# A change to a kernel

A Trainium2 kernel in raw Bass. Each change is traced through the code before it is run; then its result is given, and at the end why.

## The inputs

From the reference program:

~~~python
D_MODEL = 1024
BATCH = 1
SEQ = 256
DEPTH = 2
HEAD_DIM = 64
N_SB_HEADS = 8
N_MOBA_HEADS = 8
N_ATT_HEADS = N_SB_HEADS + N_MOBA_HEADS
ATT_W = N_ATT_HEADS * HEAD_DIM
SB_QBLOCK = 128
MOBA_BLOCK = 256
MOBA_TOPK = 3
MOBA_QBLOCK = 32
N_RET_HEADS = 4
RET_DK = D_MODEL // N_RET_HEADS
RET_DV = 2 * RET_DK
RET_QK_W = N_RET_HEADS * RET_DK
RET_V_W = N_RET_HEADS * RET_DV
RET_CHUNK = 128
D_FF = -(-8 * D_MODEL // 768) * 256
ROPE_THETA = 10000.0
NORM_EPS = 1e-6
GN_EPS = 1e-5
NEG = -1e30
N_EVEN = (DEPTH + 1) // 2
N_ODD = DEPTH // 2
CONV_WIDTH = 512
CONV_GROUPS = 8
CONV_K = 3
MLA_HEADS = 8
MLA_Q_LORA = 256
MLA_KV_LORA = 128
MLA_NOPE = 64
MLA_ROPE = 32
MLA_V = 64
MLA_QK = MLA_NOPE + MLA_ROPE
DIL_PATTERNS = ((128, 1), (512, 4), (2048, 16))
DIL_GROUPS = len(DIL_PATTERNS)
DIL_HEADS = 8
DIL_HEAD_DIM = 64
DIL_WIDTH = DIL_HEADS * DIL_HEAD_DIM
N_BRANCH = 3
Q_BLOCK = 128
EPS = 1e-6
SPLIT_POINTS = tuple(int(v) for v in np.cumsum(SPLIT_SIZES)[:-1])
def setup_inputs(seed=0):
    out = dict(first_inputs(seed))
    for name, value in second_inputs(seed + 1).items():
        if name != "x":
            out[name + "_2"] = value
    return out
def setup_inputs(seed=0):
    import zlib
    import numpy as np
    out = dict(_drawn_inputs(seed))
    spreads = {}
    factors = {'norm_g_2': 2.719,
     'b_gate_2': 2.784,
     'conv_b_2': 6.39,
     'q_a_norm_g_2': 8.0,
     'kv_a_norm_g_2': 8.0,
     'mla_q_norm_g_2': 8.0,
     'mla_k_norm_g_2': 8.0,
     'dil_q_norm_g_2': 8.0,
     'dil_k_norm_g_2': 8.0}
    for name, (base, spread) in spreads.items():
        noise = np.random.default_rng([zlib.crc32(name.encode()), seed]).standard_normal(out[name].shape)
        drawn = base * np.exp(spread * noise) if base else spread * noise
        out[name] = jnp.asarray(drawn.astype(out[name].dtype))
    for name, factor in factors.items():
        out[name] = (out[name] * factor).astype(out[name].dtype)
    return out
~~~

## The kernel

This version passes the check below. Parts that the changes do not touch are left out, as marked.

~~~python
from contextlib import ExitStack
import numpy as np
import concourse.bass as bass
from concourse import mybir
D = 1024
T = 256
P = 128
KT = D // P
HD = 64
D_FF = 2816
FT = D_FF // P
EPS = 1e-6
GN_EPS = 1e-5
MASKED = 1e30
LAYERS2 = 2
B_QKV = 0
B_ATT_O = B_QKV + 24
B_FFN0 = B_ATT_O + 8
B_DOWN0 = B_FFN0 + 2 * FT
B_RET = B_DOWN0 + FT
B_RET_O = B_RET + 48
B_FFN1 = B_RET_O + 16
B_DOWN1 = B_FFN1 + 2 * FT
B_HYB = B_DOWN1 + FT
HYB_BLOCKS = 88 + 12 + 8
N_BLOCKS = B_HYB + LAYERS2 * HYB_BLOCKS
G_QKV = 0
G_ATT_O = 24
G_FFN0 = G_ATT_O + 8
G_DOWN0 = G_FFN0 + 2 * FT
G_RET = G_DOWN0 + 8
G_RET_O = G_RET + 48
G_FFN1 = G_RET_O + 8
G_DOWN1 = G_FFN1 + 2 * FT
G_HYB = G_DOWN1 + 8
HYB_TILES = 88 + 24 + 8
G_END = G_HYB + LAYERS2 * HYB_TILES
assert B_HYB % 4 == 0 and HYB_BLOCKS % 4 == 0 and G_HYB % 4 == 0 and HYB_TILES % 4 == 0
C_G0 = 0
C_FINAL = C_G0 + 32
C_RETGN = C_FINAL + 8
C_ADAB = C_RETGN + 16
C_HYB = C_ADAB + 96
L_NORM = 0
L_BGATE = 8
L_CONVW = L_BGATE + 24
L_CONVB = L_CONVW + 12
L_QA = L_CONVB + 4
L_KVA = L_QA + 2
L_DQ = L_KVA + 1
L_DK = L_DQ + 3
LC = L_DK + 3
N_COLS = C_HYB + LAYERS2 * LC
H_BZ, H_DQ, H_DV, H_CZ, H_A = 4, 8, 32, 44, 48
H_MERGE = 64
H_WO = 100
DIL = (1, 4, 16)
N_BACK = (128, 128, 128)
ORDER = (1, 0, 2)
SLOPES = [2.0 ** (-8.0 * (n + 1) / 24) for n in range(24)]
HYB_S = 4 + 4 + 8 + 24
HYB_T = 2 + 1 + 24 + 8 + 8 + 16
HYB_O = 8
ATT_S = ["m0", "m1", "m2", "m3", "z0", "z1", "m4", "m5", "z2", "z3", "m6", "m7", "z4", "z5", "z6", "z7",
         "c0", "c1", "c2", "c3", "c4", "c5", "c6", "c7"]
L1_S = len(ATT_S)
L1_T = 8 + 4
L1_O = 8
BESIDE = [[] for _ in range(18)]
for _n in range(H_MERGE - H_CZ):
    BESIDE[0 if _n < 3 else _n - 2 if _n < 12 else _n - 3].append(H_CZ + _n)
TAKEN = [BESIDE[0][:1], BESIDE[0][1:]] + BESIDE[1:17]
ADA_SLOTS = 5
# ... lines 74 to 81 stand in the diff
DIST = (slice(0, 512), slice(512, 768), slice(768, 1024))
PLACES = [((slice(0, T), slice(0, T)), (slice(T, 2 * T), slice(512, 768))),
          ((slice(0, P), slice(T, 384)), (slice(P, T), slice(768, 896))),
          ((slice(0, P), slice(384, 512)), (slice(P, T), slice(896, 1024)))]
def spans(i):
    return (slice(0, 512), slice(512, 1024)) if i >= 8 else (slice(0, P), slice(P, 384))
def even_odd(ap):
    return ap.rearrange("p (i two) -> p two i", two=2)
def score_uses(i):
    return 8 + min(i + 1, 8) + 3 * max(0, i - 7)
class Ring:
    def __init__(self, slots, base=0):
        self.slots, self.base, self.n = slots, base, 0
    def next(self):
        n = self.n
        self.n += 1
        freed = self.base + (n - self.slots + 1 if n >= self.slots else 0)
        return n % self.slots, freed, self.base + n + 1
class Chain:
    def __init__(self, eng, sem):
        self.eng, self.sem, self.n = eng, sem, 0
    def add(self, ins):
        ins.then_inc(self.sem, 1)
        self.n += 1
        return self.n
    def wait(self, n=None):
        self.eng.wait_ge(self.sem, self.n if n is None else n)
    def link(self, ins):
        self.add(ins)
        self.wait()
    def restart(self):
        self.eng.sem_clear(self.sem)
        self.n = 0
def build(nc, a, out):
    fp32 = mybir.dt.float32
    f32r = mybir.dt.float32r
    ALU = mybir.AluOpType
    ACT = mybir.ActivationFunctionType
    AX = mybir.AxisListType.X
    LNEXP = "natural_log_exp_and_others"
    ctx = ExitStack()
    with ctx:
        def sb(name, shape, dt=fp32, stack=ctx):
            return stack.enter_context(nc.sbuf_tensor(name, shape, dt))
        def sem(name):
            return ctx.enter_context(nc.semaphore(name))
        x = sb("x", [P, KT, T])
        sq = sb("sq", [P, KT, T])
        hb = sb("hb", [P, 24])
        slopes = sb("slopes", [P, 24])
        h = sb("h", [P, KT, 2 * T], f32r)
        silc = sb("silc", [P, 2 * 8])
        raw = sb("raw", [P, 4, 1024])
        whi = sb("whi", [P, 4, 1024], f32r)
        wlo = sb("wlo", [P, 4, 1024], f32r)
        rstd = sb("rstd", [P, T])
        cols = sb("cols", [P, N_COLS])
        lcol = sb("lcol", [P, LC])
        nq = sb("nq", [P, 3])
        mod = sb("mod", [P, 96])
        modA = sb("modA", [P, 8])
        ident = sb("ident", [P, P])
        ones = sb("ones", [P, P])
        mark = sb("mark", [P, HYB_S])
        cmask = sb("cmask", [P, 384])
        G = ctx.enter_context(nc.psum_tensor("G", [P, 2, 512], fp32))
        S = ctx.enter_context(nc.psum_tensor("S", [P, 3, 512], fp32))
        Tp = ctx.enter_context(nc.psum_tensor("Tp", [P, 2, 512], fp32))
        O = ctx.enter_context(nc.psum_tensor("O", [P, 512], fp32))
        first = ExitStack()
        sb("gap_first", [P, 8], stack=first)
        aw = sb("aw", [P, ADA_SLOTS, 1024], stack=first)
        cs = sb("cs", [P, 1024], stack=first)
        silcb = sb("silcb", [P, 8, 32], stack=first)
        att = ExitStack()
        sqk = sb("sqk", [P, 8, T], stack=att)
        mqk = sb("mqk", [P, 8, T], stack=att)
        mro = sb("mro", [P, 8, T], stack=att)
        rtmp = sb("rtmp", [P, 2, T], stack=att)
        vtok = sb("vtok", [P, 2, 1024], stack=att)
# ... lines 162 to 219 left out
        at = sb("at", [P, 4, T], stack=second)
# ... lines 221 to 322 left out
        def _(sp_):
# ... lines 324 to 348 left out
        def _(pool):
# ... lines 350 to 370 left out
        def _(pe):
            def run(b, g, n_out, k_of, moving, b4=0, g4=0, each_k=None, half=None):
                t = 0
                for m in range(n_out):
# ... lines 375 to 377 left out
                    for k in range(k_of):
# ... lines 379 to 392 left out
                        elif half is not None and k == k_of - 1:
# ... lines 394 to 422 left out
            def run_tokens(b, g, j, b4=0, g4=0, by_parity=False):
                for jj, tt in {0: ((0, 0), (0, 1)), 1: ((1, 0), (1, 1)), 2: ((2, 0),), 3: ((3, 0), (2, 1), (3, 1))}[j]:
# ... lines 425 to 443 left out
                    elif jj == 3:
# ... lines 445 to 480 left out
            def keep_busy(n, bank):
                for _ in range(n):
# ... lines 483 to 506 left out
            def ada_cols(half, vec):
# ... lines 508 to 510 left out
                elif vec:
# ... lines 512 to 519 left out
            def use_s():
                slot, freed, _ = s_ring.next()
# ... lines 522 to 524 left out
            def use_t():
                slot, freed, _ = t_ring.next()
# ... lines 527 to 529 left out
            def pv_head(odd, parts, ready, bank=None):
                to = O if bank is None else bank
                if not odd and bank is None:
                    _, freed, _ = o_ring.next()
# ... lines 534 to 537 left out
                for n, (v0, v1, p_) in enumerate(parts):
# ... lines 539 to 610 left out
            for b in range(24):
# ... lines 612 to 624 left out
                elif b >= 4:
# ... lines 626 to 682 left out
            for b in range(48):
                if b == 0:
                    run_two(B_RET, G_RET, 16)
                elif b // 16 == 1:
                    run_tokens(B_RET + b // 4 * 4, G_RET + b // 4 * 4, b % 4)
                elif b > 1:
                    run(B_RET + b, G_RET + b, 1, 8, of_h)
                if b in RET_PARTS:
                    for hh, part in RET_PARTS[b]:
                        if part == 0:
                            ret_scores(hh)
                        elif part == 1:
                            ret_out(hh)
                        elif part == 3:
# ... lines 697 to 701 left out
            for l in range(LAYERS2):
# ... lines 703 to 707 left out
                def use_s():
                    slot, freed, _ = s_ring.next()
                    pe.wait_ge(s_free, freed)
                    return slot
                def use_t():
                    slot, freed, _ = t_ring.next()
                    pe.wait_ge(t_free, freed)
                    return slot
                def to_keys(src, at_cols):
                    slot = use_t()
                    for j, c in enumerate(at_cols):
# ... lines 719 to 825 left out
                def pair_outs(p):
                    _, freed, _ = o_ring.next()
# ... lines 828 to 831 left out
                    for grp in range(1 if last < 8 else 3):
                        for kt in range(2):
                            for e in range(2):
# ... lines 835 to 839 left out
                                elif grp == 0:
# ... lines 841 to 885 left out
        def _(act):
# ... lines 887 to 909 left out
            def evac_t(dst, n=384, scale=1.0):
                slot, _, done = t_ring.next()
# ... lines 912 to 947 left out
            def softplus_part(g2):
                z2 = zs[:, 2 * g2:2 * g2 + 2, :]
                s2 = sp[:, 2 * g2:2 * g2 + 2, :]
                act.wait_ge(s_free, ATT_S.index(f"z{2 * g2 + 1}") + 1)
# ... lines 952 to 954 left out
            def sb_weights(hh):
                act.wait_ge(s_free, ATT_S.index(f"c{hh}") + 1)
# ... lines 957 to 960 left out
            def moba_exps(i):
                act.wait_ge(s_free, ATT_S.index(f"m{i}") + 1)
# ... lines 963 to 975 left out
                    hi(b + 4)
                    return
                if b < 8:
                    dst, scale = mqk[:, b, :], -HD ** -0.5 if b < 4 else 1.0
                else:
                    dst, scale = sqk[:, (b - 12) // 2 + 4 * (b % 2), :], 1.0 if b % 2 else HD ** -0.5
                act.activation(dst, first_tile(b) if b < 4 else gslot(b), ACT.Copy, scale=scale)\
                   .then_inc(slot_free[b % 4], 1)
                hi(b + 4)
            for b in range(25):
                if b in (15, 17, 19, 21):
                    o_split((b - 15) // 2)
                if 13 <= b <= 20:
                    evac_t(pt[:, (b - 13) % 2, :])
                if b >= 1:
                    qkv_tile(b - 1)
                if 12 <= b < 20:
                    moba_exps(b - 12)
                if b in (16, 18, 20, 22):
                    softplus_part(b // 2 - 8)
                if b == 23:
                    for hh in range(4):
                        sb_weights(hh)
            o_split(4)
            for hh in range(4, 8):
                sb_weights(hh)
            for p in range(5, 8):
                o_split(p)
            def x_squares(b, n_blocks, g, ends, last=False):
                for bb in range(n_blocks):
                    if bb == 2:
                        act.preload_act_table_set(LNEXP)
                    for m in range(8):
                        if ends[m] == bb:
                            if m < 7 and not last:
                                hi(b + bb + 4)
                            act.wait_ge(slot_free[(g + m) % 4], taken(g + m))
                            square_x(m)
                    if bb not in ends or last:
                        if not (last and bb >= n_blocks - 4):
                            hi(b + bb + 4)
            one_each = list(range(8))
            two_each = [2 * m + 1 for m in range(8)]
            of_down = [-(-FT * (m + 1) // 8) - 1 for m in range(8)]
            x_squares(B_ATT_O, 8, G_ATT_O, one_each)
            def ffn(b, g):
                with act.Fori(0, FT // 2) as i:
                    for q in range(2):
                        gg = g + 2 * q
                        act.wait_ge(blk_done, b + 2 * q + 1 + 4 * i)
                        act.activation(sg[:, q, :], gslot(gg), ACT.Silu).then_inc(slot_free[gg % 4], 1)
                        hi(b + 2 * q + 4, i)
                        hi(b + 2 * q + 5, i)
                        act.wait_ge(slot_free[(gg + 1) % 4], taken(gg + 1) + i)
                        act.activation(ah[:, i * 2 + q, 0:T], af[:, q, :], ACT.Copy).then_inc(ah_hi, 1)
            root(1)
            norm_hi(8, 8, 24)
            hi(B_FFN0 + 3)
            ffn(B_FFN0, G_FFN0)
            x_squares(B_DOWN0, FT, G_DOWN0, of_down)
            root(2)
            norm_hi(16, 16, 48)
            hi(B_RET + 3)
            act.dma_start(rcos[:, :], a["rcos"]).then_inc(in_ret, 16)
            act.dma_start(rsin[:, :], a["rsin"]).then_inc(in_ret, 16)
            act.dma_start(dec[:, :, :], a["dec"]).then_inc(in_ret, 16)
            def ret_part(hh, part):
                if part == 1:
                    out4 = S[:, 1:3, :].rearrange("p b (m t) -> p (b m) t", m=2)
                    act.wait_ge(r_o, hh + 1)
                    if hh == 0:
                        act.wait_ge(rope_ready, 4)
                    act.activation(sq[:, 4:8, :], out4, ACT.Square).then_inc(r_sq, 1)
                    if hh:
                        act.wait_ge(r_lo, hh)
                    act.activation(sq[:, 0:4, :], out4, ACT.Copy).then_inc(r_of, 1)
                elif part == 3:
                    slot, _, done = t_ring.next()
                    act.preload_act_table_set(LNEXP)
                    act.wait_ge(t_done, done)
# ... lines 1056 to 1061 stand in the diff
                g = G_RET + b
                if b // 16 == 1 and b % 4 == 2:
                    act.wait_ge(tok_done, 2 + b // 4 - 3)
                    evac_tokens(g - 2, rv[:, :, (b - 18) * P:(b - 14) * P], 0, vsum[:, b // 4 - 4, :, :])
                act.wait_ge(blk_done, B_RET + b + 1)
                if b < 16:
                    act.activation(rqk[:, b, :], gslot(g), ACT.Copy, scale=1.0 if b < 8 else 256 ** -0.5)\
                       .then_inc(slot_free[g % 4], 1)
                elif b < 32:
                    if b % 4 == 3:
                        evac_tokens(g - 3, rv[:, :, (b - 19) * P:(b - 15) * P], 1, vsum[:, b // 4 - 4, :, :])
                else:
                    act.activation(rg[:, b - 32, :], gslot(g), ACT.Silu).then_inc(slot_free[g % 4], 1)
                hi(B_RET + b + 4)
                for hh, part in RET_PARTS.get(b, ()):
                    ret_part(hh, part)
            x_squares(B_RET_O, 16, G_RET_O, two_each)
            root(3)
            norm_hi(24, 24, 72)
            hi(B_FFN1 + 3)
            ffn(B_FFN1, G_FFN1)
            def entry_tile(l, m, g, r4):
                act.wait_ge(slot_free[g % 4], taken(g) + r4)
                if l == 0 and m == 0:
                    act.wait_ge(gain0_ready, 1)
                act.activation(u[:, m, 0:T], x[:, m, :], ACT.Identity, scale=entry_gain(l, m)).then_inc(u_hi, 1)
                square_x(m)
                if l == 0:
                    act.activation(sqf[:, m, :], x[:, m, :], ACT.Square, scale=cols[:, C_FINAL + m:C_FINAL + m + 1])\
                       .then_inc(sqf_ready, 1)
            for bb in range(FT):
                if bb == 2:
                    act.preload_act_table_set(LNEXP)
                if bb < FT - 1:
                    hi(B_DOWN1 + bb + 4)
                for m in range(8):
                    if of_down[m] == bb:
                        entry_tile(0, m, G_DOWN1 + m, 0)
            hi(B_DOWN1 + FT + 3)
            for l in range(LAYERS2):
                b4, g4 = l * (HYB_BLOCKS // 4), l * (HYB_TILES // 4)
                t_ring = Ring(2, L1_T + l * HYB_T)
                s_base = L1_S + l * HYB_S
                def wait_t():
                    slot, _, done = t_ring.next()
                    act.wait_ge(t_done, done)
                    return slot
                def next_hi(j):
                    if j + 4 < HYB_BLOCKS:
                        hi(B_HYB + j + 4, b4)
                def done(j):
                    act.wait_ge(blk_done, B_HYB + j + 1 + 4 * b4)
                def freed(ins, j):
                    ins.then_inc(slot_free[(G_HYB + j) % 4], 1)
                def raw_out(j):
                    done(j)
                    dst = cF[:, j, :] if j < 3 else kpT if j == 3 else bz[:, j - 4, :]
                    src = gslot(G_HYB + j)
                    freed(act.activation(dst, src[0:32, :] if j == 3 else src, ACT.Copy), j)
                def norm_tiles(ks):
                    for k in ks:
                        act.wait_ge(t_ready, 32 + l * 8 + k + 1)
                        act.activation(h[:, k, 0:T], sq[:, k, :], ACT.Copy).then_inc(hi_ready, 1)
                raw_out(0)
                raw_out(1)
                act.wait_ge(ss_done, 5 + l)
                if l == 0:
                    chain.link(act.activation(at[:, 2, :], S[:, 2, 0:T], ACT.Ln, bias=EPS, scale=1.0 / D))
                    act.activation(at[:, 3, :], at[:, 2, :], ACT.Exp, scale=-1.0).then_inc(ra_ready, 1)
                    act.activation(ra[:, :], at[:, 2, :], ACT.Exp, scale=-0.5).then_inc(ra_ready, 1)
                    next_hi(0)
                    act.wait_ge(mf_ready, 1)
                    chain.link(act.activation(at[:, 3, :], at[:, 3, :], ACT.Ln, bias=EPS, scale=1.0 / D))
                    act.activation(at[:, 3, :], at[:, 3, :], ACT.Exp, scale=-0.5).then_inc(mf_root, 1)
                else:
                    chain.link(act.activation(rstd[:, :], S[:, 2, 0:T], ACT.Ln, bias=EPS, scale=1.0 / D))
                    act.activation(rstd[:, :], rstd[:, :], ACT.Exp, scale=-0.5).then_inc(rstd_ready, 1)
                    next_hi(0)
                next_hi(1)
                act.dma_start(wuq, a["uq"][l]).then_inc(in_small, 16)
# ... lines 1142 to 1164 left out
                def d_root(j):
# ... lines 1166 to 1168 left out
                    act.activation(at[:, j % 2, :], Tp[:, slot, 0:T], ACT.Ln, bias=EPS, scale=1.0 / HD).then_inc(t_free, 1)
                    act.wait_ge(t_free, L1_T + l * HYB_T + t_ring.n)
                    act.activation(at[:, j % 2, :], at[:, j % 2, :], ACT.Exp, scale=-0.5).then_inc(d_rs, 1)
# ... lines 1172 to 1213 left out
                def exps(i):
# ... lines 1215 to 1221 left out
                    for qt, r in enumerate(spans(i)):
# ... lines 1223 to 1228 left out
                def head_block(j):
# ... lines 1230 to 1233 left out
                    elif kind == 0:
                        freed(act.activation(at[:, 0, :], gslot(G_HYB + j), ACT.Copy), j)
                    elif kind == 3:
                        act.activation(at[:, 2, :], gslot(G_HYB + j), ACT.Tanh, scale=0.5).then_inc(tanh_ready, 1)
                    next_hi(j)
                for i in range(18):
# ... lines 1240 to 1243 left out
                    if i >= 1:
                        for j in TAKEN[i]:
                            if j >= H_A and (j - H_A) % 4 == 3:
                                t = (j - H_A) // 4
                                y_split(t, (a_ready, l * 4 + t + 1), at[:, 3, :])
# ... lines 1249 to 1280 left out
        def _(dve):
# ... lines 1282 to 1317 left out
            def wait_s():
                slot, _, done = s_ring.next()
# ... lines 1320 to 1389 left out
            for b in range(25):
# ... lines 1391 to 1413 left out
                for r, bb in enumerate(ATT_DOTS):
# ... lines 1415 to 1417 left out
                o_split(p)
            ada_later(len(ATT_DOTS))
            norms = [0]
            def x_update(b, n_blocks, g, ends, gate, scale=None, last=False, later=()):
                norms[0] += 1
                dve.wait_ge(ada_done, 8 * gate + 8 - 16)
                def add_squares(m):
                    dve.wait_ge(sq_ready, 8 * norms[0] + m + 1)
                    if m > 1:
                        chain.wait()
                    ins = dve.tensor_tensor(sq[:, 0, :], sq[:, 0, :], sq[:, m, :], ALU.add)
                    if m < KT - 2:
                        chain.add(ins)
                    else:
                        ins.then_inc(sq_summed, 1)
                for bb in range(n_blocks):
                    for m in range(8):
                        if ends[m] == bb:
                            if m >= 2:
                                add_squares(m - 1)
                            dve.wait_ge(blk_done, b + bb + 1)
                            dve.scalar_tensor_tensor(out=x[:, m, :], in0=gslot(g + m),
                                                     scalar=mod[:, 8 * gate + m:8 * gate + m + 1], in1=x[:, m, :],
                                                     op0=ALU.mult, op1=ALU.add).then_inc(slot_free[(g + m) % 4], 1)
                            if scale is not None and m == 6:
                                mod_gain(scale, C_G0 + 8 * norms[0])
                    if bb < n_blocks - (4 if last else 1):
                        lo(b + bb + 4)
                    if bb < len(later):
                        ada_later(later[bb])
            one_each = list(range(8))
            two_each = [2 * m + 1 for m in range(8)]
            of_down = [-(-FT * (m + 1) // 8) - 1 for m in range(8)]
            x_update(B_ATT_O, 8, G_ATT_O, one_each, 2, 4, later=(21, 22, 23))
            def ffn(b, g, later=()):
                for i in range(FT // 2):
                    for q in range(2):
                        gg = g + 2 * q
                        lo(b + 2 * q + 4, i)
                        dve.wait_ge(blk_done, b + 2 * q + 2 + 4 * i)
                        dve.wait_ge(slot_free[gg % 4], taken(gg) + i)
                        dve.tensor_tensor(af[:, q, :], gslot(gg + 1), sg[:, q, :],
                                          ALU.mult).then_inc(slot_free[(gg + 1) % 4], 1)
                        lo(b + 2 * q + 5, i)
                        dve.wait_ge(ah_hi, ah_base[0] + i * 2 + q + 1)
                        dve.tensor_tensor(ah[:, i * 2 + q, T:2 * T], af[:, q, :], ah[:, i * 2 + q, 0:T],
                                          ALU.subtract).then_inc(ah_ready, 1)
                        if 2 * i + q < len(later):
                            ada_later(later[2 * i + q])
            ah_base = [0]
            norm(2, 8, 8, col(modA, 0), col(mod, 24), [B_FFN0 + 3])
            ffn(B_FFN0, G_FFN0, range(24, 46))
            x_update(B_DOWN0, FT, G_DOWN0, of_down, 5, 7, later=range(46, 68))
            norm(3, 16, 16, col(modA, 0), col(mod, 48), [B_RET + 3])
            def rope_ret(n):
                A, B = rqk[:, 8 * n:8 * n + 8:2, :], rqk[:, 8 * n + 1:8 * n + 8:2, :]
                cos, sin = bc(rcos[:, :], 4), bc(rsin[:, :], 4)
                for g in range(G_RET + 8 * n + 4, G_RET + 8 * n + 8):
                    dve.wait_ge(slot_free[g % 4], taken(g))
                dve.tensor_tensor(sq[:, 0:4, :], A, sin, ALU.mult)
                chain.link(dve.tensor_tensor(sq[:, 4:8, :], B, sin, ALU.mult))
                dve.tensor_tensor(A, A, cos, ALU.mult)
                chain.link(dve.tensor_tensor(B, B, cos, ALU.mult))
                dve.tensor_tensor(A, A, sq[:, 4:8, :], ALU.subtract)
                dve.tensor_tensor(B, B, sq[:, 0:4, :], ALU.add).then_inc(rope_ready, 1)
                dve.wait_ge(rope_ready, 3 + n)
            def ret_part(hh, part):
                if part == 0:
                    dve.wait_ge(r_sc, hh + 1)
                    dve.tensor_tensor(rp[:, hh % 2, 0:T], S[:, 0, 0:T], dec[:, hh, :], ALU.mult)
                    dve.tensor_tensor(rp[:, hh % 2, T:384], S[:, 0, T:384], dec[:, hh, 0:P], ALU.mult).then_inc(r_pt, 1)
                elif part == 2:
                    dve.wait_ge(r_sq, hh + 1)
                    chain.link(dve.tensor_tensor(sq[:, 4:6, :], sq[:, 4:6, :], sq[:, 6:8, :], ALU.add))
                    dve.tensor_tensor(sq[:, 4, :], sq[:, 4, :], sq[:, 5, :], ALU.add).then_inc(r_added, 1)
                elif part == 3:
                    dve.wait_ge(r_norm, hh + 1)
                    for m in range(4):
                        c = C_RETGN + 4 * hh + m
                        ins = dve.scalar_tensor_tensor(out=sq[:, m, :], in0=sq[:, m, :], scalar=cols[:, c:c + 1],
# ... lines 1498 to 1503 stand in the diff
            def centre(hh):
                for g in range(G_RET + 16 + 4 * hh, G_RET + 20 + 4 * hh):
                    dve.wait_ge(slot_free[g % 4], taken(g))
                v = rv[:, :, 512 * hh:512 * hh + 512]
                dve.tensor_tensor(vm4[:, hh, :], vsum[:, hh, :, 0], vsum[:, hh, :, 1], ALU.add).then_inc(rv_mean, 1)
                dve.wait_ge(rv_mean, hh + 1)
                dve.scalar_tensor_tensor(out=v, in0=vm4[:, hh, :].unsqueeze(2).broadcast_to([P, 2, 512]), scalar=-1.0 / 512,
                                         in1=v, op0=ALU.mult, op1=ALU.add).then_inc(rv_ready, 1)
            dve.wait_ge(in_ret, 48)
            for b in range(48):
                lo(B_RET + b + 4)
                if b in RET_DOTS:
                    ada_later(68 + RET_DOTS.index(b))
                if b in (20, 24, 28, 32):
                    centre(b // 4 - 5)
                if b in (8, 16):
                    rope_ret(b // 8 - 1)
                for hh, part in RET_PARTS.get(b, ()):
                    ret_part(hh, part)
            x_update(B_RET_O, 16, G_RET_O, two_each, 8, 10)
            ah_base[0] = FT
            norm(4, 24, 24, col(modA, 0), col(mod, 72), [B_FFN1 + 3])
            ffn(B_FFN1, G_FFN1)
            def entry_low(l, m):
                dve.wait_ge(u_hi, 8 * l + m + 1)
                dve.scalar_tensor_tensor(out=u[:, m, T:2 * T], in0=x[:, m, :], scalar=entry_gain(l, m), in1=u[:, m, 0:T],
                                         op0=ALU.mult, op1=ALU.subtract).then_inc(u_lo, 1)
            def entry_add(l, m):
                sets = [(sq, sq_ready, 8 * (4 + l), sq_summed)]
                if l == 0:
                    sets.append((sqf, sqf_ready, 0, sqf_summed))
                if m > 1:
                    chain.wait()
                for t, ready, base, summed in sets:
                    dve.wait_ge(ready, base + m + 1)
                    ins = dve.tensor_tensor(t[:, 0, :], t[:, 0, :], t[:, m, :], ALU.add)
                    if m < KT - 2:
                        chain.add(ins)
                    else:
                        ins.then_inc(summed, 1)
            def entry_tile(l, m, low):
                if m == KT - 1:
                    entry_add(l, m - 1)
                    entry_low(l, m)
                low()
                if m < KT - 1:
                    entry_low(l, m)
                    if m >= 2:
                        entry_add(l, m - 1)
            dve.wait_ge(ada_done, 8 * 11 + 8 - 16)
            c = C_HYB + L_NORM
            dve.tensor_tensor(gain0, cols[:, C_FINAL:C_FINAL + 8], cols[:, c:c + 8], ALU.mult).then_inc(gain0_ready, 1)
            dve.wait_ge(gain0_ready, 1)
            for bb in range(FT):
                if bb in of_down:
                    m = of_down.index(bb)
                    dve.wait_ge(blk_done, B_DOWN1 + bb + 1)
                    dve.scalar_tensor_tensor(out=x[:, m, :], in0=gslot(G_DOWN1 + m), scalar=mod[:, 88 + m:89 + m],
                                             in1=x[:, m, :], op0=ALU.mult,
                                             op1=ALU.add).then_inc(slot_free[(G_DOWN1 + m) % 4], 1)
                    dve.wait_ge(slot_free[(G_DOWN1 + m) % 4], taken(G_DOWN1 + m))
                    entry_tile(0, m, lambda: lo(B_DOWN1 + bb + 4))
                else:
                    lo(B_DOWN1 + bb + 4)
            chain.link(dve.memset(ua[:, 0:2], 0.0))
            for l in range(LAYERS2):
                b4, g4 = l * (HYB_BLOCKS // 4), l * (HYB_TILES // 4)
                s_ring = Ring(3, L1_S + l * HYB_S)
                def next_lo(j):
                    if j + 4 < HYB_BLOCKS:
                        lo(B_HYB + j + 4, b4)
                def done(j):
                    dve.wait_ge(blk_done, B_HYB + j + 1 + 4 * b4)
                def freed(ins, n):
                    ins.then_inc(slot_free[(G_HYB + n) % 4], 1)
                def wait_s():
                    slot, _, d_ = s_ring.next()
                    dve.wait_ge(s_done, d_)
                    return slot
                dve.tensor_copy(lcol[:, :], cols[:, C_HYB:].rearrange("p (l c) -> p l c", l=LAYERS2)[:, l, :])\
# ... lines 1584 to 1596 left out
                if l == 0:
                    dve.wait_ge(ra_ready, 1)
                    dve.tensor_tensor(at[:, 3, :], S[:, 1, 0:T], at[:, 3, :], ALU.mult).then_inc(mf_ready, 1)
# ... lines 1600 to 1602 left out
                    chain.link(dve.tensor_tensor(rstd[:, :], at[:, 3, :], ra[:, :], ALU.mult))
# ... lines 1604 to 1692 left out
                def d_norm_tile(j):
# ... lines 1694 to 1696 left out
                    dve.scalar_tensor_tensor(out=dqk[:, j, :], in0=dqk[:, j, :], scalar=gain, in1=at[:, j % 2, :],
# ... lines 1698 to 1725 left out
                def minima(i):
                    s = i % 2
                    for grp in ORDER if i >= 8 else (0,):
                        slot = wait_s()
                        if i >= 8:
                            j = 3 * (i - 8) + ORDER.index(grp)
# ... lines 1732 to 1736 left out
                        for qt, (r, to) in enumerate(PLACES[grp] if i >= 8 else zip(spans(i), spans(i))):
# ... lines 1738 to 1744 left out
                def normalise(i):
# ... lines 1746 to 1748 left out
                    for qt, r in enumerate(spans(i)):
# ... lines 1750 to 1756 left out
                def head_block(j):
# ... lines 1758 to 1765 left out
                    if kind == 1:
                        done(j)
                        dve.wait_ge(slot_free[(n - 1) % 4], taken(n - 1) + g4)
                        freed(dve.tensor_tensor(ua[:, 2:2 + T], gslot(n), at[:, 0, :], ALU.mult), j)
                        dve.wait_ge(slot_free[n % 4], taken(n) + g4)
                        w = [lcol[:, L_CONVW + 4 * tap + t:L_CONVW + 4 * tap + t + 1] for tap in range(3)]
                        chain.link(dve.tensor_scalar(at[:, 1, :], ua[:, 0:T], w[0], lcol[:, L_CONVB + t:L_CONVB + t + 1],
                                                     ALU.mult, ALU.add))
                        for tap in (1, 2):
                            chain.link(dve.scalar_tensor_tensor(out=at[:, 1, :], in0=ua[:, tap:tap + T], scalar=w[tap],
                                                                in1=at[:, 1, :], op0=ALU.mult, op1=ALU.add))
                    if kind == 2:
                        done(j)
                        freed(dve.tensor_tensor(at[:, 1, :], gslot(n), at[:, 1, :], ALU.mult), j)
                    if kind == 3:
                        dve.wait_ge(tanh_ready, l * 12 + (8 + t + 1))
                        freed(dve.scalar_tensor_tensor(out=at[:, 2, :], in0=at[:, 2, :], scalar=1.0, in1=gslot(n),
                                                       op0=ALU.add, op1=ALU.mult), j)
                        dve.wait_ge(slot_free[n % 4], taken(n) + g4)
                        dve.scalar_tensor_tensor(out=at[:, 3, :], in0=at[:, 1, :], scalar=0.5, in1=at[:, 2, :],
# ... lines 1786 to 1794 left out
                for i in range(18):
# ... lines 1796 to 1804 left out
                    if i >= 1:
                        for j in TAKEN[i]:
                            if j >= H_A and (j - H_A) % 4 == 3:
                                y_split((j - H_A) // 4, at[:, 3, :])
# ... lines 1809 to 1900 left out
def lay_out(i):
# ... lines 1902 to 1917 left out
    for l in range(LAYERS2):
        w = i["w_in_2"][l]
        at = np.cumsum([0] + [512] * 4 + [256, 128, 32, 512] + [1536] * 3 + [512, 3072])
        a_b, a_c, a_x, a_z, c_q, c_kv, k_pe, b_z, dq, dk, dv, c_z, gate = (w[:, p:q] for p, q in zip(at[:-1], at[1:]))
# ... lines 1922 to 1965 left out
~~~

## The check

Each version is built for the chip and then run in the instruction-level simulator with its race detector on. The run must end, and the outputs must be finite and agree with the reference within bounds. A version can fail by a data race, a semaphore race, a deadlock, NaN or inf, wrong values, a read of memory that it has not written, or a refusal by the build. The simulator fills memory that was never written with NaN and refuses most reads of bytes that still belong to an earlier tile.

## Change 1, to the kernel above

~~~diff
--- before.py
+++ after.py
@@ -74,8 +74,10 @@
 ADA_LATER = 80
 RET_PARTS = {}
 for _n in range(4):
-    for _part, _b in enumerate((32, 33, 34, 36 if _n < 3 else 35)):
-        RET_PARTS.setdefault(_b + 4 * _n, []).insert(0 if _part == 0 else 1, (_n, _part))
+    for _part, _b in enumerate((32, 33, 34, 36 if _n < 3 else 35, 37 if _n < 3 else 35)):
+        RET_PARTS.setdefault(_b + 4 * _n, []).append((_n, _part))
+for _parts in RET_PARTS.values():
+    _parts.sort(key=lambda at: (at[1] > 0, at[0], at[1]))
 ATT_DOTS = sorted([b for b in range(1, 25) if b not in (5, 8, 9, 10, 11)] + [23])
 RET_DOTS = [b for b in range(17, 32) if b % 4]
 WEIGHT_TILES = ((256, 768, 384, 896), (0, 512, 128, 640))
@@ -1056,6 +1058,7 @@
                     act.activation(rstd[:, :], Tp[:, slot, 0:T], ACT.Ln, bias=GN_EPS, scale=1.0 / 512).then_inc(t_free, 1)
                     act.wait_ge(t_free, done)
                     act.activation(rstd[:, :], rstd[:, :], ACT.Exp, scale=-0.5).then_inc(r_norm, 1)
+                elif part == 4:
                     act.wait_ge(r_y, hh + 1)
                     act.activation(yr[:, 4 * hh:4 * hh + 4, 0:T], sq[:, 0:4, :], ACT.Copy).then_inc(r_hi, 1)
             for b in range(48):
@@ -1498,6 +1501,7 @@
                                                        in1=rstd[:, :], op0=ALU.mult, op1=ALU.mult)
                     chain.link(ins)
                     dve.tensor_tensor(sq[:, 0:4, :], sq[:, 0:4, :], rg[:, 4 * hh:4 * hh + 4, :], ALU.mult).then_inc(r_y, 1)
+                elif part == 4:
                     dve.wait_ge(r_hi, hh + 1)
                     dve.tensor_tensor(yr[:, 4 * hh:4 * hh + 4, T:2 * T], sq[:, 0:4, :], yr[:, 4 * hh:4 * hh + 4, 0:T],
                                       ALU.subtract).then_inc(r_lo, 1)
~~~

### Trace

1. Hunks in order.
 - Hunk 1, module level: `RET_PARTS` gains a fifth part per head, at 37 + 4n for n < 3 and at 47 for n = 3. Each block's list is then sorted by `(part > 0, head, part)`.
 - Hunk 2, ScalarE: the `r_y` wait and the copy `sq[:, 0:4]` → `yr` high half (inc `r_hi`) move from part 3 to part 4.
 - Hunk 3, VectorE: the `r_hi` wait and the subtract into `yr` low half (inc `r_lo`) move from part 3 to part 4.
 - No shape, allocation or PSUM bank changes.

2. The table by hand: 32:(0,0); 33:(0,1); 34:(0,2); 36:(1,0),(0,3); 37:(0,4),(1,1); 38:(1,2); 40:(2,0),(1,3); 41:(1,4),(2,1); 42:(2,2); 44:(3,0),(2,3); 45:(2,4),(3,1); 46:(3,2); 47:(3,3),(3,4). The old `insert` gave (1,0),(0,3) at 36, so parts 0 to 3 keep their relative order. The lists are sorted in place while only `values()` is iterated, which is legal Python.

3. Does TensorE misread part 4? Its branches are `part == 0`, `part == 1`, `elif part == 3`. Part 2 already falls past the first tests. Lines 697 to 701 are left out; no printed line acts on 4.

4. Could block 37 deadlock? ScalarE's part (1,1) does `act.wait_ge(r_lo, 1)` before copying into `sq[:, 0:4]`. The `r_lo` increment now sits in VectorE's block 37 and needs `r_hi` 1. ScalarE raises `r_hi` in (0,4), and the key (True,0,4) sorts before (True,1,1), so the increment precedes the wait on that queue. VectorE has no branch for part 1, so it goes directly through (0,4).

5. What does (0,4) on ScalarE need? `r_y` 1, raised by VectorE in block 36 after (1,0), which waits `r_sc` 2, and (0,3), which waits `r_norm` 1. TensorE meets (1,0) and (0,3) in block 36 as well; ScalarE raises `r_norm` in block 36 after `t_done`. VectorE then runs `lo(B_RET + 41)` before its part 4, while ScalarE issues `hi(B_RET + 41)` before its own part 4. Neither weight split stands behind the `r_y` or `r_hi` wait of the same block. The bodies of `hi` and `lo` are left out, but their places relative to each block's parts are unchanged.

6. Middle trip, block 41: (1,4) waits `r_y` 2 and gives `r_hi` 2; VectorE waits `r_hi` 2 and gives `r_lo` 2; (2,1) on ScalarE waits `r_lo` 2. Last trip, block 47: (3,3) then (3,4) on both engines, the former unsplit sequence, ending at `r_lo` 4.

7. Is `sq[:, 0:4]` overwritten early now that head 0 holds it for longer? The only printed writer in between is the ScalarE copy for head 1, after `r_lo` 1. That increment follows the subtract's read, and the subtract waited for `r_hi`, completion of ScalarE's read. Part 2 of head 1 touches only `sq[:, 4:6]` and `sq[:, 6:8]`.

8. `sq[:, 4:8]` is squared for head 1 in block 37 with no wait on `r_lo`. Its last reader was the summing work behind `t_done`, which ScalarE awaited in (0,3), block 36. VectorE's part 3 reads and writes only indices 0 to 3. `sq[:, 4:8]` is disjoint from the delayed subtract.

9. `rstd`: the next write is the `Ln` of (1,3) in block 40. VectorE's reads for head 0 complete before `r_y` 1, since `chain.link(ins)` precedes the final multiply. ScalarE waited for `r_y` 1 in block 37, so the overwrite is ordered.

10. Same-engine visibility matters on VectorE, because the Trainium skill (VectorE page) says its DRAIN does not make read-after-write safe. The subtract reads `sq[:, 0:4]` written by the multiply of block 36. The multiply's `r_y` is awaited by ScalarE, whose `r_hi` is awaited by VectorE; that closes it by completion.

11. New ScalarE neighbours: the `Silu` for block 37 now lies between `Exp` and the `yr` copy. It writes `rg[:, 5, :]`; VectorE's part 3 for head 0 reads `rg` 0 to 3, all issued before `r_norm` 1. As for tables, the ScalarE page says copy is in every set, so the moved `Copy` needs no particular set. `Silu` already followed `Exp` whenever the next block came.

12. Does a reader of `yr` come early? Heads 0 to 2 now finish in blocks 37, 41 and 45, head 3 in block 47. The counts of `r_hi` and `r_lo` stay 4 each. The projection's own wait lines are left out, though increments retain head order, so any count means the same head. Arithmetic and operands are unchanged.

13. Weighing: the riskiest access is the head n+1 copy into `sq[:, 0:4]` in the same block as the delayed `yr` split. It is closed by `act.wait_ge(r_lo, hh)` together with the sort key that puts (n,4) before (n+1,1). The remaining doubt lies in the omitted TensorE lines. The forecast is a pass.

Verdict before the run: it passes the check (chance of passing: 94 in 100).

### Result

The version passed the check.

## Why change 1 passed

A near version deadlocked:

~~~text
DeadlockException: Deadlock detected!
simulate(): machine quiescent with 20 timeline(s) still parked — deadlock:
  core 0 I-11815: parked on SemWait { wait: SyncWait { sync_type: semaphore, id: 176, ant_name: Some("r_lo"), wait_mode: sem_ge_imm, wait_value: Some(1), wait_reg: None }, receive_overhead_ns: 8 }
  core 0 I-14815: parked on SemWait { wait: SyncWait { sync_type: semaphore, id: 175, ant_name: Some("r_hi"), wait_mode: sem_ge_imm, wait_value: Some(1), wait_reg: None }, receive_overhead_ns: 7 }
[cut]
~~~

From that version to this one:

~~~diff
--- before.py
+++ after.py
@@ -78,5 +78,5 @@
         RET_PARTS.setdefault(_b + 4 * _n, []).append((_n, _part))
 for _parts in RET_PARTS.values():
-    _parts.sort(key=lambda at: (0, 4, 1, 2, 3).index(at[1]) if len({n for n, _ in _parts}) > 1 else at[1])
+    _parts.sort(key=lambda at: (at[1] > 0, at[0], at[1]))
 ATT_DOTS = sorted([b for b in range(1, 25) if b not in (5, 8, 9, 10, 11)] + [23])
 RET_DOTS = [b for b in range(17, 32) if b % 4]
~~~

Head 1's part 1 and head 0's part 4 share block 37. On ScalarE, part (1,1) runs `act.wait_ge(r_lo, hh)` with value 1, and only (0,4) leads to that increment: ScalarE copies and raises `r_hi`, then VectorE waits `r_hi` 1 and raises `r_lo`. So (0,4) must come first, and the key `(at[1] > 0, at[0], at[1])` makes it so. It reads only the element, and it keeps part 0 first where a block has one.

The near version meant the same order through `(0, 4, 1, 2, 3).index(at[1])`, guarded by `len({n for n, _ in _parts}) > 1`. In CPython a list looks empty while its own `sort` calls the key, so the guard is false and the key is plain `at[1]`. Block 37 becomes (1,1),(0,4). The message shows that cycle: `r_lo` parked at 1 (I-11815, likely ScalarE) and `r_hi` parked at 1 (I-14815, likely VectorE). The wait cycle follows from the code, the parked values come from the message, and the empty-list rule is Python's own. The message does not name the engines.

The trace in hindsight. The forecast was right. Step 4 decided it: (True,0,4) sorts before (True,1,1), so `r_hi` 1 is issued ahead of the wait on `r_lo` 1. The recount gives 37, 41 and 45 as the blocks shared by part 4 of one head and part 1 of the next, with 47 holding (3,3),(3,4). Step 8 rested partly on left-out lines, since the reader of the summed squares on TensorE is not printed; steps 3 and 12 said the same of TensorE's remaining code. The pass settles those doubts for the simulator only; a run on the chip is not run.

To carry over. When a stage is split so that its tail shares a block with the next head's start, run each engine's list by hand and check that the tail's increment precedes the wait that needs it. If a sort key decides that order, check that the key does not read the list being sorted.
